# A change to a kernel

A Trainium2 kernel in raw Bass. Each change is traced through the code before it is run; then its result is given, and at the end why.

## The inputs

From the reference program:

~~~python
D_MODEL = 2048
BATCH = 1
SEQ = 256
DEPTH = 1
GRID_W = 64
CTX_LEN = 256
EPS = 1e-6
CONV_DIM = D_MODEL // 2
CONV_WIDTH = 31
SGU_DIM = D_MODEL // 2
SGU_CHUNK = 128
SGU_GROUPS = SGU_DIM // 128
NA_HEAD_DIM = 64
NA_HEADS = (D_MODEL // 2) // NA_HEAD_DIM
NA_DIM = NA_HEADS * NA_HEAD_DIM
NA_KH = 8
NA_KW = 16
N_BRANCH = 3
D_FF = 4 * D_MODEL
Q_OFF = 2 * CONV_DIM + 2 * SGU_DIM
K_OFF = Q_OFF + NA_DIM
V_OFF = K_OFF + NA_DIM
G_OFF = V_OFF + NA_DIM
IN_DIM = G_OFF + N_BRANCH * D_MODEL
NEG_INF = -1e30
DEPTH_2 = 2
DSW_HEADS = 8
DSW_HEAD_DIM = D_MODEL // 16
DSW_WIDTH = DSW_HEADS * DSW_HEAD_DIM
DSW_PATTERNS = ((128, 1), (512, 4), (2048, 16))
DSW_BLOCK = 128
GLA_HEADS = 4
GLA_DK = D_MODEL // 16
GLA_DV = D_MODEL // 8
GLA_QK_WIDTH = GLA_HEADS * GLA_DK
GLA_WIDTH = GLA_HEADS * GLA_DV
GLA_RANK = 16
GLA_TAU = 16.0
S5_WIDTH = D_MODEL // 2
S5_GROUP = 16
S5_GROUPS = S5_WIDTH // S5_GROUP
S5_STATE = 64
S5_DT_MIN = 1e-3
S5_DT_MAX = 1e-1
HGRN_HEADS = 8
CHUNK = 64
def setup_inputs(seed=0):
    out = dict(first_inputs(seed))
    for name, value in second_inputs(seed + 1).items():
        if name != "x":
            out[name + "_2"] = value
    return out
def setup_inputs(seed=0):
    import zlib
    import numpy as np
    out = dict(_drawn_inputs(seed))
    spreads = {}
    factors = {'b_in': 5.337,
     'conv_b': 8.0,
     'conv_ln_g': 3.045,
     'conv_ln_b': 8.0,
     'sgu_ln_b': 8.0,
     'na_rpb': 3.451,
     'b_o': 4.946,
     'b_ff1': 3.814,
     'b_ff2': 4.899,
     's5_b_glu_2': 3.553,
     'sgu_ln_g': 3.409}
    for name, (base, spread) in spreads.items():
        noise = np.random.default_rng([zlib.crc32(name.encode()), seed]).standard_normal(out[name].shape)
        drawn = base * np.exp(spread * noise) if base else spread * noise
        out[name] = jnp.asarray(drawn.astype(out[name].dtype))
    for name, factor in factors.items():
        out[name] = (out[name] * factor).astype(out[name].dtype)
    return out
~~~

## The kernel

This version passes the check below. Parts that the changes do not touch are left out, as marked.

~~~python
from contextlib import ExitStack, contextmanager
import numpy as np
import concourse.bass as bass
import concourse.mybir as mybir
F32 = mybir.dt.float32
I32 = mybir.dt.int32
ACT = mybir.ActivationFunctionType
ALU = mybir.AluOpType
AX_X = mybir.AxisListType.X
ds = bass.ds
P = 128
D = 2048
KT = D // P
HW = D // 2
HT = HW // P
T = 256
FF = 4 * D
EPS = 1e-6
NEG = -1e30
TAPS = 31
PAD = TAPS // 2
GRID = 64
WIN = 16
NHEAD = 16
DRS = 15
DCS = 31
PADW = 127
LEVELS = 8
TWO_PI = 6.283185307179586
ROUND = 12582912.0
A1, A2, SU, SV, WQ, WK, WV, WG = 0, 1024, 2048, 3072, 4096, 5120, 6144, 7168
PACKS = (
    (("b_in", 104), ("norm1_g", 16), ("conv_b", 8)),
    (("b_mod", 96), ("norm2_g", 16), ("b_o", 16)),
    (("b_ff1", 64), ("b_ff2", 16), ("norm_g_2", 32), ("final_g_2", 16)),
    (("c", 16), ("c_ctx", 16), ("conv_ln_g", 8), ("conv_ln_b", 8), ("sgu_ln_g", 8), ("sgu_ln_b", 8),
     ("gla_b_gate_2", 4), ("gla_norm_g_2", 8), ("s5_d_2", 8), ("s5_b_glu_2", 8), ("hgrn_norm_g_2", 8)),
    (("final_g", 16), ("hgrn_gamma_2", 16)),
)
COL = {}
for _n, _pack in enumerate(PACKS):
    _at = _n * P
    for _name, _rows in _pack:
        COL[_name] = _at
        _at += _rows
STREAM = (
    ("a2", "w_in", A2, 2, 16, 128), ("a1", "w_in", A1, 2, 16, 128),
    ("su", "w_in", SU, 2, 16, 128), ("sv", "w_in", SV, 2, 16, 128),
    ("q", "w_in", WQ, 2, 16, 128), ("k", "w_in", WK, 2, 16, 128), ("v", "w_in", WV, 2, 4, 512),
    ("gate_conv", "w_in", WG, 4, 16, 128), ("out_conv", "w_conv_out", 0, 2, 8, 256),
    ("gate_sgu", "w_in", WG + D, 4, 16, 128), ("out_sgu", "w_sgu_out", 0, 2, 8, 256),
    ("gate_att", "w_in", WG + 2 * D, 4, 2, 256), ("out_att", "w_na_out", 0, 2, 8, 256),
    ("o", "w_o", 0, 1, 16, 128), ("o_pairs", "w_o", 512, 3, 2, 256),
    ("ff1", "w_ff1", 0, 1, 16, 128), ("ff1_pairs", "w_ff1", 512, 15, 2, 256), ("ff2_pairs", "w_ff2", 0, 16, 64, 256),
# ... lines 55 to 61 stand in the diff
    ("glu", "s5_w_glu_2", 0, 1, 8, 256),
    ("cd_out", "cd_w_out_2", 0, 4, 16, 128),
)
FIRST = ("a2", "a1", "su", "sv", "q", "k", "v")
MIXED = ("gate_conv", "out_conv", "gate_sgu", "out_sgu", "gate_att", "out_att")
ROUNDS = {s[0]: s[3] for s in STREAM}
WIDE = {s[0]: s[5] // P for s in STREAM}
GLOW = 5120
def first_slot(name):
    return 2 * KT + 4 * sum(s[3] for s in STREAM[:[s[0] for s in STREAM].index(name)])
def second_layer(q):
    return q // 16, q % 16 // 2, q % 2
CHUNK_AT = (*range(16), *range(19, 38, 2), 39, 39, 39, 40, 40, 40, 42, 42, 42, 43, 43, 43, 44, 44, 44, 45, 45, 45,
            46, 46, 46, 47, 48, 48, 48, 48, 49, 49, 49, 49, 50, 50, 50, 50, 51, 51, 51, 51)
assert len(CHUNK_AT) == 64
RECUR_VALUES = {9: 0, 11: 1, 13: 2, 15: 3, 23: 4, 25: 5, 29: 6, 31: 7}
RECUR_SCORES = {6 + u: u for u in range(8)} | {20 + u: 8 + u for u in range(4)} | {26 + u: 12 + u for u in range(4)}
RECUR_SUMS = {18: 0, 33: 1}
class Count:
    def __init__(self, sem, step=1):
        self.sem, self.step, self.n, self.round, self.per = sem, step, 0, None, 0
    def up(self):
        self.n += 1
        return self.step
    def now(self, more=0):
        n = (self.n + more) * self.step
        return n if self.round is None else self.round * (self.per * self.step) + n
    def next(self):
        self.n += 1
        return self.now()
@contextmanager
def rounds(eng, n, per):
    start = {c: c.n for c in per}
    with eng.Fori(0, n) as i:
        for c, k in per.items():
            c.round, c.per = i, k
        yield i
    for c, k in per.items():
        assert c.n - start[c] == k, (c.sem, c.n - start[c], k)
        c.round, c.n = None, start[c] + n * k
def program(nc, dram, out):
    ctx = ExitStack()
    with ctx:
# ... lines 105 to 107 left out
        arena = sb("arena", [P, 41984])
# ... lines 109 to 119 left out
        s5p = sb("s5p", [P, 12, 32])
        psum = ctx.enter_context(nc.psum_tensor("psum", [P, 8, 512], F32))
        bias_rows = nc.dram_tensor("bias_rows", (NHEAD, DRS, PADW), F32).ap()
        def at(off, *shape):
            n = int(np.prod(shape))
            v = arena[:, off:off + n]
            if len(shape) == 2:
                return v.rearrange("p (a b) -> p a b", a=shape[0])
            if len(shape) == 3:
                return v.rearrange("p (a b c) -> p a b c", a=shape[0], b=shape[1])
            return v
        X = at(0, KT, T)
        H = at(4096, KT, 2 * T)
        HL = H[:, :, 0:T]
        GATE = H[:, :, T:2 * T]
        SUMSQ, SQT = at(40176, 1, T), at(40432, T)
        SUM2 = at(41456, 1, T)
        RS, MEAN, TMP = at(40688, T), at(40944, T), at(41200, 2, T)
        SGB = at(41712, P)
        WMASK = at(41840, GRID)
        XNORM, XN, CN = at(14336, 2, D), at(18432, 2, D), at(14336, 2, D)
        PACK = [at(24576 + P * n, P) for n in range(5)]
        TAPN = at(25216, HW)
        MODROW = at(26864, 2, 512)
        padrow = at(28912, 2, PADW)[0:120]
        NQ, NK = at(12288, HT, T), at(14336, HT, 2 * T)
        ATT = NQ
        NV = at(18432, 4, HW)
        PR = at(24576, 2, 2, 512)
        PT = at(33008, 2, 512)
        BIAS = at(34032, NHEAD, 6, GRID)
        MACC, CHUNK = at(34032, D), [at(36080, D), at(38128, D)]
        CV = at(22528, HT, T)
        U = at(24576, HT, T + 2 * PAD)
        ZU, ZV = at(26864, HT, T), at(28912, HT, T)
        SQ, VT = at(30960, HT, T), at(30960, 2, HW)
        MIX = at(28912, KT, T)
        SGN, WST = at(30960, HT, P), at(33008, HT, P)
        H2 = at(4096, KT, T)
        HID = at(8208, FF // P, T)
        XS, X21 = at(24592, 7, HT, P), at(13328, HT, P)
        TB, TB0 = [at(o, 4, HT, P) for o in (4096, 14352)]
        TH = [at(4096 + 2048 * e, 4, 4, P) for e in range(2)]
# ... lines 163 to 168 stand in the diff
        U2A, U2B = at(28688, 12, T), at(24592, 4, T)
        U2 = lambda k: U2A[:, k, :] if k < 12 else U2B[:, k - 12, :]
        U3, U4 = at(18432, KT, T), at(16384, KT, T)
        RSV = at(40688, 2, T)
        FG2 = gain[:, 0, :]
        LC, LMASK = at(32256, 2, T), at(32768, LEVELS, P)
        DIFF, DIFF2 = at(36080, 2, T).bitcast(I32), at(36592, 2, T).bitcast(I32)
        MASK, CNT = at(37104, 2, T), at(37616, 2, T)
        IDX, IDXF = at(38128, 3, P).bitcast(I32), at(38512, 2, P)
        S5N, S5DT = at(19216, 384), at(19600, 2)
        S5BN, S5B = at(19608, 2, 32, 16), at(20632, 1024)
        S5C, S5CI = at(21656, HT, P), at(22680, HT, P)
        S5T, CMASK, S5U = at(23704, 32, 16), at(24216, P), at(31760, 32)
        PW = at(33792, 768).rearrange("p (c l j r) -> p c l j r", c=2, l=4, r=3)
        BT, CT = at(36080, 2, HT, P), at(38128, 2, HT, P)
        BOUND = craw
        VA = at(8192, 2, HW)
        QA, KA = at(10240, HT, T), at(12288, HT, T)
        QB, KB = at(14336, 4, T), at(15360, 4, T)
        VB = at(16384, 2, HW)
        GG = at(18432, 4, T)
        GATE2 = at(19456, KT, T)
        Y = at(23552, KT, T)
        GLO = at(32000, T)
        GLW, GWG = taps.rearrange("p a b -> p (a b)"), cvec.rearrange("p a b -> p (a b)")
        GTMP = at(19456, 4, T)
        DP, PTD = at(27648, 2, 384), at(28416, 384)
        GLA = {"K": KB, "Q": QB, "V": VB, "D": GG, "F": at(24576, 1024), "A": at(23552, LEVELS, P),
               "W": [None] + [at(19456 + 1024 * l, 1024) for l in range(4)] + [at(27648 + 1024 * l, 1024)
                                                                              for l in range(4)],
               "SC": at(12288, 2, 3, P), "SQ": at(28800, HT, T)}
        SU5 = at(8192, HT, T)
        SX = [at(10240 + 8192 * h, 8192).rearrange("p (c j r m) -> p c j r m", c=2, j=16, r=4) for h in range(2)]
        ST = [at(34560, 1024), at(40944, 1024)]
        Y5 = at(26624, HT, T)
        FD, QD = at(28672, HT, T), at(30720, HT, T)
        YD = QD
        ID = at(10240, 2, HW)
        GATE3 = at(20480, KT, T)
        SIG = at(33792, HT, T)
        Y5P = at(4096, HT, T)
        KH = at(24576, HT, T)
# ... lines 211 to 215 left out
        def sem(name):
            if name not in sems:
                sems[name] = ctx.enter_context(nc.semaphore(name))
            return sems[name]
# ... lines 220 to 224 left out
        def col(name, k=0, n=1):
            return cols[:, COL[name] + k:COL[name] + k + n]
# ... lines 227 to 275 left out
        def _(pe):
# ... lines 277 to 300 left out
            def one_slot(name, x, c, s, N=T, order=None, before=None, mid=None):
                kt, width = (8, 256) if WIDE[name] == 2 else (16, P)
                w = slot(s, width)
                take(s, c)
                ks = order or range(kt)
                for m in range(WIDE[name]):
                    for j, k in enumerate(ks):
                        if mid is not None and (m, j) == ((0, 8) if WIDE[name] == 1 else (1, 0)):
                            mid()
                        if before is not None and m == 0:
                            before(k)
                        mm = pe.matmul(psum[:, s, m * N:(m + 1) * N], w[:, k, m * P:(m + 1) * P], x(k)[:, 0:N],
                                       start=(j == 0), stop=(j == kt - 1))
                        if m == j == 0:
                            leave(mm, s)
                mm.then_inc(sem(full(c, s)), n[full(c, s)].up())
            def quarters(s, f, m):
                return ring[:, s, :].rearrange("p (i f m c) -> p i f m c", f=2, m=2, c=P)[:, :, f, m]
            def pair(p, x, tb, mid=None):
                a, b, s0 = 2 * (p % 2), 2 * (p % 2) + 1, 2 * (p % 2)
                for s in (s0, s0 + 1):
                    slot(s, 2 * P)
                take(a, "dve")
                take(b, "dve")
                for o, f, m, t in ((psum[:, a, 0:P], 0, 0, 0), (psum[:, a, P:2 * P], 1, 0, 1),
                                   (psum[:, b, 3 * P:4 * P], 1, 1, 6)):
                    for j in range(HT):
                        mm = pe.matmul(o, quarters(s0 + j // 4, f, m)[:, j % 4], x(t, j), start=(j == 0),
                                       stop=(j == HT - 1))
                        if p == 0 and t == j == 0:
                            leave(mm, s0)
                            held[0] = False
                if mid is not None:
                    mid()
                pe.wait_ge(sem("weight_sums"), n["weight_sums"].next())
                for i, t, o in ((0, 3, psum[:, b, P:2 * P]), (1, 5, psum[:, b, 2 * P:3 * P]),
                                (2, 4, psum[:, a, 2 * P:3 * P]), (3, 2, psum[:, b, 0:P])):
                    for j in range(HT):
                        mm = pe.matmul(o, tb[:, i, j, :], x(t, j), start=(j == 0), stop=(j == HT - 1))
                        if i == 0 and j < 2:
                            mm.then_inc(sem(f"slot{s0 + j}_used"), 1)
                    if i == 1:
                        mm.then_inc(sem("differences_used"), n["differences_used"].up())
                    elif i == 2:
                        mm.then_inc(sem(full("dve", a)), n[full("dve", a)].up())
                    elif i == 3:
                        mm.then_inc(sem(full("dve", b)), n[full("dve", b)].up())
            def halves(x, sums):
                def of(t, j):
                    if t < 3:
                        return x[:, 2 * j + (t > 0), P * (t == 2):P * (t == 2) + P]
                    return sums[t - 3][:, j, :]
                return of
            def tiles_of(x):
                return lambda k: x[:, k, :]
            def stationary(name, x, c, N=T):
                slots(name, c, lambda i, s: one_slot(name, tiles_of(x), c, s, N))
            def beside(name, x, c, side, N=T, mid=None):
                for q in range(4 * ROUNDS[name]):
                    one_slot(name, tiles_of(x), c, q % 4, N, mid=None if mid is None else (lambda q=q: mid(q)))
# ... lines 361 to 486 left out
            for q in range(8):
                one_slot("a2", tiles_of(HL), "act", q % 4, before=modulated if q == 0 else None)
# ... lines 489 to 553 left out
            pe.wait_ge(sem("input_sums"), n["input_sums"].next())
            for p in range(8):
                pair(p, halves(HL, SG), TG)
# ... lines 557 to 559 left out
            for q in range(4):
                one_slot("o", tiles_of(MIX), "dve", q)
            pe.wait_ge(sem("input_sums"), n["input_sums"].next())
            for p in range(6):
                pair(p, halves(MIX, SG), TG)
            def mean_squares(parts, b):
                pe.wait_ge(sem("squares_ready"), n["squares_ready"].next())
                take(b, "dve")
                for m, part in enumerate(parts):
                    mm = pe.matmul(psum[:, b, m * T:(m + 1) * T], ones[:, :], part[:, 0, :], start=True, stop=True)
                mm.then_inc(sem(full("dve", b)), n[full("dve", b)].up())
            def unscaled(name, u, s):
# ... lines 572 to 576 left out
                return dict(before=last)
            def stream_unscaled(name, u, q, sums, N=T, late=0):
                kw = unscaled(name, u, q) if q == 0 else {}
                if q == late > 0:
                    sums()
                one_slot(name, u if name == "qkb" else tiles_of(u), "dve", q, N, mid=sums if q == late == 0 else None, **kw)
# ... lines 583 to 629 left out
            for q in range(4):
                stream_unscaled("ff1", U1, q, lambda: mean_squares((SUMSQ,), 4), T + 1, late=1)
            pe.wait_ge(sem("input_sums"), n["input_sums"].next())
            for p in range(30):
                pair(p, lambda t, j: XS[:, t, j, :], TB0 if p == 0 else TB)
# ... lines 635 to 709 left out
                    if t == 11:
                        head_sums(GLA["SQ"], 0, 2)
                    if 18 <= t <= 34 and t % 2 == 0:
                        if t > 18:
                            dil_values((t - 20) // 2)
                        if t < 34:
                            dil_scores((t - 18) // 2)
                    elif 18 < t < 34:
                        dil_turn((t - 19) // 2)
                return side
            def low_rank():
                n["load_glw"].n += 2
                pe.wait_ge(sem("load_glw"), n["load_glw"].now())
                take(4, "act")
                for k in range(KT):
                    mm = pe.matmul(psum[0:16, 4, 0:T], GLW[:, 16 * k:16 * k + 16], H2[:, k, :], start=(k == 0),
                                   stop=(k == KT - 1))
                mm.then_inc(sem(full("act", 4)), n[full("act", 4)].up())
            def decays():
                pe.wait_ge(sem("low_ready"), n["low_ready"].next())
                for p in range(2):
                    take(5 + p, "dve")
                    for m in range(2):
                        mm = pe.matmul(psum[:, 5 + p, m * T:(m + 1) * T],
                                       GWG[0:16, (2 * p + m) * P:(2 * p + m + 1) * P], GLO[0:16, :], start=True,
                                       stop=True)
                    mm.then_inc(sem(full("dve", 5 + p)), n[full("dve", 5 + p)].up())
            for q in range(4):
                stream_unscaled("qkb", U2, q, lambda: mean_squares((SUMSQ, SUM2), 4), late=2)
            pe.wait_ge(sem("normed"), n["normed"].next())
            for q in range(4, 8):
                one_slot("qkb", tiles_of(H2), "act", q % 4)
                if q == 4:
                    low_rank()
                elif q == 5:
                    decays()
            beside_tokens("vb", H2, "act", alone)
            beside_tokens("va", H2, "act", beside_ab(0))
            beside("qa", H2, "act", beside_ab(8))
            beside("ka", H2, "act", beside_ab(16))
            beside("gate_ab", H2, "act", beside_ab(24))
            def last_gated(k):
# ... lines 752 to 759 stand in the diff
                c = "dve" if ut < 4 else "act"
                pe.wait_ge(sem(free(c, ut % 4)), n[full(c, ut % 4)].now(1))
                for j in range(4):
                    r = slice(32 * j, 32 * j + 32)
                    take(4 + j, "act")
                    for c in range(2):
                        mm = pe.matmul(psum[:, 4 + j, c * T:(c + 1) * T], BT[r, c, ut, :], SU5[r, ut, :], start=True,
                                       stop=True)
                    mm.then_inc(sem(full("act", 4 + j)), n[full("act", 4 + j)].up())
            def s5_outputs(half):
                pe.wait_ge(sem("states_ready"), n["states_ready"].next())
                for q in range(4):
                    ut, b, o = 4 * half + q, 4 + 2 * half + q // 2, (q % 2) * T
                    if q % 2 == 0:
                        take(b, "dve")
                    for j in range(4):
                        r = slice(32 * j, 32 * j + 32)
                        for c in range(2):
                            mm = pe.matmul(psum[r, b, o:o + T], CT[:, c, ut, r],
                                           SX[half][:, c, 4 * q + j].rearrange("p r m -> p (r m)"), start=(c == 0),
                                           stop=(c == 1))
                    if q % 2 == 1:
                        mm.then_inc(sem(full("dve", b)), n[full("dve", b)].up())
            def beside_fd(q):
                if q == 0:
                    s5_inputs(7)
            def beside_qd(q):
                if q == 5:
                    s5_outputs(0)
            def beside_id(q):
                if q == 6:
                    s5_outputs(1)
            def recur(t):
                if t in RECUR_VALUES:
                    head_values(HG, RECUR_VALUES[t], 1)
                if t in RECUR_SCORES:
                    u = RECUR_SCORES[t]
                    if u % 8 == 0:
                        pe.wait_ge(sem("levels_ready"), n["levels_ready"].next())
                    level_scores(HG, u // 2, u % 2)
                if t in RECUR_SUMS:
# ... lines 801 to 807 stand in the diff
                    one_slot("u", tiles_of(H2), "act", q % 4)
                if q >= 1:
                    s5_inputs(q - 1)
            beside("fd", H2, "act", beside_fd)
            beside("qd", H2, "act", beside_qd)
            beside_tokens("id", H2, "act", beside_id)
            pe.wait_ge(sem("id_ready"), n["id_ready"].next())
            beside("gate_cd", H2, "act", lambda q: recur(2 * q + 1), mid=lambda q: recur(2 * q))
            pe.wait_ge(sem("s5_gelu"), n["s5_gelu"].next())
            beside("glu", Y5, "act", lambda q: recur(33 + 2 * q), mid=lambda q: recur(32 + 2 * q))
            def both_gated(k):
                if k == HT:
                    pe.wait_ge(sem("recur_gated"), n["recur_gated"].next())
                elif k == 0:
                    n["glu_gated"].n = 4
                    pe.wait_ge(sem("glu_gated"), n["glu_gated"].now())
            def turn_result(q):
                pe.wait_ge(sem("result_tile"), n["result_tile"].next())
                if q % 2 == 1:
                    turn([(U4[:, q - 1 + m, t * P:(t + 1) * P], (2 * t + m) * P) for t in range(2) for m in range(2)],
                         4 + (q // 2) % 2, "act")
            for q in range(16):
                one_slot("cd_out", lambda k: Y5P[:, k, :] if k < HT else YD[:, k - HT, :], "dve", q % 4,
                         order=(*range(HT, KT), *range(HT)), before=both_gated if q == 0 else None)
                if q > 0:
                    turn_result(q - 1)
            turn_result(15)
            pe.wait_ge(sem("squares_ready"), n["squares_ready"].next())
            take(6, "dve")
            for t in range(2):
                mm = pe.matmul(psum[:, 6, t:t + 1], SUMSQ[:, 0, t * P:(t + 1) * P], ones[:, 0:1], start=True, stop=True)
            mm.then_inc(sem(full("dve", 6)), n[full("dve", 6)].up())
        @block.scalar
        def _(act):
            n = Counts()
            A = act.activation
            def settled(name, banks=range(4)):
                for b in banks:
                    act.wait_ge(sem(free("act", b)), n[free("act", b)].now())
                act.sem_inc(sem(name), n[name].up())
            def begin():
                for b in range(8):
# ... lines 850 to 891 left out
            for k in range(0, KT, 2):
                b = 6 + (k // 2) % 2
                act.wait_ge(sem(full("act", b)), n[full("act", b)].next())
                A(X[:, k:k + 2, :], psum[:, b, :].rearrange("p (a t) -> p a t", a=2), ACT.Copy).then_inc(
# ... lines 896 to 905 left out
            def tiles(name, dst, func, bias=None, scale=1.0):
                def fn(i, s):
                    for m in range(WIDE[name]):
                        k = i * (4 * WIDE[name]) + (s * WIDE[name] + m)
                        kw = {} if bias is None else {"bias": bias[0][:, ds(i * (4 * WIDE[name]) + (
# ... lines 911 to 999 left out
            for p in range(8):
                act.wait_ge(sem("pair_ready"), n["pair_ready"].next())
                for m in range(2):
                    i = 4 * (p % 2) + 2 * m
                    ins = A(GATE[:, 2 * p + m, :], STAGE[:, i:i + 2, :].rearrange("p a t -> p (a t)"), ACT.Sigmoid,
                            bias=col("b_in", (WG + 2 * D) // P + 2 * p + m))
# ... lines 1006 to 1046 left out
            def hidden_pair(p):
                act.wait_ge(sem("pair_ready"), n["pair_ready"].next())
                half = [STAGE[:, 4 * (p % 2) + 2 * m:4 * (p % 2) + 2 * m + 2, :] for m in range(2)]
                for m in range(2):
                    A(half[m], half[m], ACT.Relu, bias=col("b_ff1", 4 + 2 * p + m)).then_inc(
# ... lines 1052 to 1103 left out
                        act.sem_inc(sem("gates_ready"), n["gates_ready"].up())
# ... lines 1105 to 1125 left out
                act.sem_inc(sem("gates_ready"), n["gates_ready"].up())
# ... lines 1127 to 1164 left out
        def _(pool):
# ... lines 1166 to 1197 left out
            for j in range(64):
                before = 32 + CHUNK_AT[j] - 1
                s = before % 4
                pool.wait_ge(sem(f"slot{s}_used"), before // 4 + 1 + (s == 3))
# ... lines 1202 to 1227 left out
        def _(v):
# ... lines 1229 to 1262 left out
                ins.then_inc(sem("vector_step"), n["vector_step"].up())
            def done():
                v.wait_ge(sem("vector_step"), n["vector_step"].now())
            def TT(o, a, b, op):
                step(v.tensor_tensor(o, a, b, op))
                done()
            fast = [0]
# ... lines 1270 to 1273 left out
            def pair_differences(name, p, tb):
                loaded(first_slot(name) + 2 * p, 2)
                if p >= 1:
                    n["differences_used"].n = fast[0] + p
                    v.wait_ge(sem("differences_used"), n["differences_used"].now())
                s0 = 2 * (p % 2)
                w = ring[:, s0:s0 + 2, :].rearrange("p s (i f m c) -> p (s i) f m c", f=2, m=2, c=P)
                step(v.tensor_tensor(tb[:, 0:2], w[:, :, :, 1].rearrange("p i f c -> p f i c"),
                                     w[:, :, 0].rearrange("p i m c -> p m i c"), ALU.subtract))
                done()
                return w
            def pair_sums(p, w, tb):
                if p >= 1:
                    v.wait_ge(sem(full("dve", 2 - s_of(p))), n[full("dve", 2 - s_of(p))].now(1))
                TT(tb[:, 2], w[:, :, 1, 1], tb[:, 0], ALU.subtract)
                if p >= 1:
                    v.wait_ge(sem(full("dve", 3 - s_of(p))), n[full("dve", 3 - s_of(p))].now(1))
                v.tensor_tensor(tb[:, 3], w[:, :, 1, 0], tb[:, 2], ALU.subtract).then_inc(
                    sem("weight_sums"), n["weight_sums"].up())
                v.wait_ge(sem("weight_sums"), n["weight_sums"].now())
            def s_of(p):
                return 2 * (p % 2)
            def add_products(e, a, b):
                two = lambda i, j: STAGE[:, i:j + 1:j - i, :]
                v.wait_ge(sem(full("dve", a)), n[full("dve", a)].next())
                step(v.tensor_copy(STAGE[:, 9, :], psum[:, a, 0:P]))
                done()
                v.tensor_tensor(two(4 * e, 8), over(STAGE[:, 9, :], 2),
# ... lines 1302 to 1305 left out
                TT(two(4 * e + 2, 9), over(STAGE[:, 8, :], 2), psum[:, b, P:3 * P].rearrange("p (a c) -> p a c", a=2), ALU.add)
                step(v.tensor_tensor(STAGE[:, 4 * e + 2, :], STAGE[:, 4 * e + 2, :], psum[:, b, 3 * P:4 * P], ALU.add))
                v.tensor_tensor(two(4 * e + 1, 4 * e + 3), over(STAGE[:, 9, :], 2),
# ... lines 1309 to 1312 left out
            def quarter_sums(x, o, name):
                h = [[x[:, f::2, P * t:P * t + P] for f in range(2)] for t in range(2)]
                step(v.tensor_tensor(o[0], h[1][0], h[1][1], ALU.add))
                step(v.tensor_tensor(o[2], h[0][0], h[1][0], ALU.subtract))
                done()
                TT(o[1], o[0], h[0][0], ALU.subtract)
                v.tensor_tensor(o[3], h[0][1], o[1], ALU.subtract).then_inc(sem(name), n[name].up())
                v.wait_ge(sem(name), n[name].now())
            def pairs_added(p):
                add_products(p % 2, 2 * (p % 2), 2 * (p % 2) + 1)
# ... lines 1323 to 1330 left out
            def square(x, total=SUMSQ):
                v.tensor_tensor(SQT, x, x, ALU.mult).then_inc(sem("vector_step"), n["vector_step"].up())
                v.wait_ge(sem("vector_step"), n["vector_step"].now())
                v.tensor_tensor(total[:, 0, :], total[:, 0, :], SQT, ALU.add).then_inc(
                    sem("vector_step"), n["vector_step"].up())
                v.wait_ge(sem("vector_step"), n["vector_step"].now())
            def no_squares(total=SUMSQ):
                v.memset(total, 0.0).then_inc(sem("vector_step"), n["vector_step"].up())
                v.wait_ge(sem("vector_step"), n["vector_step"].now())
# ... lines 1340 to 1349 left out
                    sem("vector_step"), n["vector_step"].up())
                v.wait_ge(sem("vector_step"), n["vector_step"].now())
# ... lines 1352 to 1354 left out
            def lead_columns(p):
                v.wait_ge(sem(full("dve", 2 + p)), n[full("dve", 2 + p)].next())
                v.tensor_tensor(mod[:, KT * p:KT * p + KT, :].rearrange("p (g m) r -> p m g r", g=4),
                                psum[:, 2 + p, 0:32].rearrange("p (m g r) -> p m g r", m=4, g=4),
                                over(col("b_mod", KT * p, KT).rearrange("p (g m) -> p m g", g=4), 2, 3), ALU.add).then_inc(
# ... lines 1360 to 1376 left out
            v.tensor_scalar(bq[:, :], col("b_in", WQ // P, HT), 0.125, None, ALU.mult).then_inc(
# ... lines 1378 to 1381 left out
            for q in range(2):
                v.scalar_tensor_tensor(out=gain[:, q, :], in0=mod[:, KT:2 * KT, q], scalar=1.0,
                                       in1=col("norm1_g", 0, KT), op0=ALU.add, op1=ALU.mult).then_inc(
                    sem("vector_step"), n["vector_step"].up())
                v.wait_ge(sem("vector_step"), n["vector_step"].now())
# ... lines 1387 to 1402 left out
            def mod_columns(i, b):
                c = 32 + KT * i
                v.wait_ge(sem(full("dve", b)), n[full("dve", b)].next())
                v.tensor_tensor(mod[:, c:c + KT, 0], psum[:, b, 0:KT], col("b_mod", c, KT), ALU.add).then_inc(
# ... lines 1407 to 1417 left out
            v.memset(U[:, :, T + PAD:T + 2 * PAD], 0.0).then_inc(sem("vector_step"), n["vector_step"].up())
            v.wait_ge(sem("vector_step"), n["vector_step"].now())
# ... lines 1420 to 1428 left out
            def tap(m):
                j, k = m // HT, m % HT
                if j == 0:
                    v.tensor_scalar(CV[:, k, :], U[:, k, 0:T], taps[:, k, 0:1], col("conv_b", k), ALU.mult,
                                    ALU.add).then_inc(sem("vector_step"), n["vector_step"].up())
                else:
                    v.wait_ge(sem("vector_step"), n["vector_step"].now(1 - HT))
                    v.scalar_tensor_tensor(out=CV[:, k, :], in0=U[:, k, j:j + T], scalar=taps[:, k, j:j + 1],
                                           in1=CV[:, k, :], op0=ALU.mult, op1=ALU.add).then_inc(
                        sem("vector_step"), n["vector_step"].up())
# ... lines 1439 to 1447 left out
            v.wait_ge(sem("vector_step"), n["vector_step"].now())
# ... lines 1449 to 1456 left out
                        sem("vector_step"), n["vector_step"].up())
                    v.wait_ge(sem("vector_step"), n["vector_step"].now())
                    v.tensor_tensor(sq, z, z, ALU.mult).then_inc(sem("squares_ready"), n["squares_ready"].up())
                return centre
            def layer_norm_scale(z, g, b_):
                finish_root(5, HW)
                v.tensor_tensor(z, z, over(RS, HT), ALU.mult).then_inc(sem("vector_step"), n["vector_step"].up())
                v.wait_ge(sem("vector_step"), n["vector_step"].now())
                for k in range(HT):
                    ins = v.tensor_scalar(z[:, k, :], z[:, k, :], col(g, k), col(b_, k), ALU.mult, ALU.add)
                ins.then_inc(sem("vector_step"), n["vector_step"].up())
                v.wait_ge(sem("vector_step"), n["vector_step"].now())
# ... lines 1469 to 1500 left out
            v.scalar_tensor_tensor(out=gain[:, 2, :], in0=mod[:, 64:64 + KT, 0], scalar=1.0, in1=col("norm2_g", 0, KT),
                                   op0=ALU.add, op1=ALU.mult).then_inc(sem("vector_step"), n["vector_step"].up())
            v.wait_ge(sem("vector_step"), n["vector_step"].now())
# ... lines 1504 to 1516 left out
                                ALU.add).then_inc(sem("vector_step"), n["vector_step"].up())
                v.wait_ge(sem("vector_step"), n["vector_step"].now())
# ... lines 1519 to 1524 left out
                v.reciprocal(small[:, 12:14], small[:, 10:12]).then_inc(sem("vector_step"), n["vector_step"].up())
                v.wait_ge(sem("vector_step"), n["vector_step"].now())
# ... lines 1527 to 1529 left out
            def attended(p):
                i, b = p // 2, p % 2
                v.wait_ge(sem(full("dve", 6)), n[full("dve", 6)].next())
                v.tensor_scalar(turned(ATT[:, i, b * P:(b + 1) * P]),
                                psum[:, 6, b * P:(b + 1) * P].rearrange("p (r c) -> p r c", c=GRID),
                                col("b_in", WV // P + i), None, ALU.add).then_inc(sem(free("dve", 6)), n[free("dve", 6)].up())
# ... lines 1536 to 1558 left out
                        v.tensor_tensor(m, m, g, ALU.add).then_inc(sem("vector_step"), n["vector_step"].up())
                        v.wait_ge(sem("vector_step"), n["vector_step"].now())
# ... lines 1561 to 1567 left out
            quarter_sums(HL, SG, "input_sums")
            def beside_out(q):
                if q == 6:
                    w = pair_differences("gate_att", 0, TG)
                    pair_sums(0, w, TG)
            branch("out_sgu", False, beside_out)
            for p in range(8):
                if p < 7:
                    w = pair_differences("gate_att", p + 1, TG)
                    pair_sums(p + 1, w, TG)
                if p >= 2:
                    v.wait_ge(sem("stage_taken"), p - 1)
                pairs_added(p)
                v.sem_inc(sem("pair_ready"), n["pair_ready"].up())
            fast[0] += 8
            branch("out_att", False, lambda q: None)
            v.sem_inc(sem("mixed"), n["mixed"].up())
            def residual(k, s, m0, bias):
                v.wait_ge(sem(full("dve", s)), n[full("dve", s)].next())
                v.tensor_scalar(TMP[:, 0, :], psum[:, s, 0:T], col(bias, k), mod[:, m0 + k, 0:1], ALU.add,
                                ALU.mult).then_inc(sem(free("dve", s)), n[free("dve", s)].up())
                v.wait_ge(sem(free("dve", s)), n[free("dve", s)].now())
                TT(X[:, k, :], X[:, k, :], TMP[:, 0, :], ALU.add)
            def gained(u, k, g, name="input_tile"):
                v.tensor_scalar(u, X[:, k, :], g, None, ALU.mult).then_inc(sem(name), n[name].up())
# ... lines 1593 to 1597 left out
            quarter_sums(MIX, SG, "input_sums")
            def mixed_tile(k, s=None):
                if s is not None:
                    residual(k, s, 32, "b_o")
                else:
                    i = 4 * (k // 2 % 2) + 2 * (k % 2)
                    o = STAGE[:, i:i + 2, :].rearrange("p a t -> p (a t)")
                    step(v.tensor_scalar(o, o, col("b_o", k), mod[:, 32 + k, 0:1], ALU.add, ALU.mult))
                    done()
                    TT(X[:, k, :], X[:, k, :], o, ALU.add)
                gained(U1[:, k, 0:T], k, gain[:, 2, k:k + 1])
            for k in range(3):
                mixed_tile(k, k)
                square(X[:, k, :])
            w = pair_differences("o_pairs", 0, TG)
            mixed_tile(3, 3)
            square(X[:, 3, :])
            pair_sums(0, w, TG)
            for p in range(6):
                if p < 5:
                    w = pair_differences("o_pairs", p + 1, TG)
                    pair_sums(p + 1, w, TG)
                pairs_added(p)
                for k in (4 + 2 * p, 5 + 2 * p):
                    mixed_tile(k)
                for k in (4 + 2 * p, 5 + 2 * p):
                    square(X[:, k, :])
            fast[0] += 6
# ... lines 1626 to 1628 left out
            TT(FG2, col("final_g", 0, KT), col("norm_g_2", 0, KT), ALU.mult)
# ... lines 1630 to 1778 left out
            def lower_bound():
                g0, g1 = col("hgrn_gamma_2", 0, HT), col("hgrn_gamma_2", HT, HT)
# ... lines 1781 to 1796 left out
            def tables(p):
# ... lines 1798 to 1826 left out
                elif p == 25:
                    TT(gain[:, 1, :], mod[:, 80:96, 0], col("b_ff2", 0, KT), ALU.mult)
                elif p in (26, 27):
                    k = HT * (p - 26)
                    TT(X[:, k:k + HT, :], X[:, k:k + HT, :], over(gain[:, 1, k:k + HT], T, 2), ALU.add)
# ... lines 1832 to 1844 left out
            def input_sums():
# ... lines 1846 to 1849 left out
                v.tensor_tensor(XS[:, 6], XS[:, 1], XS[:, 4], ALU.subtract).then_inc(
                    sem("input_sums"), n["input_sums"].up())
                v.wait_ge(sem("input_sums"), n["input_sums"].now())
# ... lines 1853 to 1887 left out
            input_sums()
            w = pair_differences("ff1_pairs", 0, TB0)
            hidden(3, 3)
            pair_sums(0, w, TB0)
            for p in range(30):
                if p < 29:
                    w = pair_differences("ff1_pairs", p + 1, TB)
                    pair_sums(p + 1, w, TB)
                else:
# ... lines 1897 to 1900 left out
                    n["differences_used"].n = fast[0] + p + 1
# ... lines 1902 to 1905 left out
                pairs_added(p)
                v.sem_inc(sem("pair_ready"), n["pair_ready"].up())
                tables(p)
            fast[0] += 30
# ... lines 1910 to 1916 left out
            def second_residual(k):
                o = STAGE[:, 2 * (k % 4):2 * (k % 4) + 2, :]
                step(v.scalar_tensor_tensor(out=X[:, k, :].rearrange("p (a c) -> p a c", a=2), in0=o,
                                            scalar=mod[:, 80 + k, 0:1],
                                            in1=X[:, k, :].rearrange("p (a c) -> p a c", a=2), op0=ALU.mult, op1=ALU.add))
                done()
                gained(U2(k), k, FG2[:, k:k + 1])
            def second_squares(k):
                square(X[:, k, :])
                step(v.tensor_scalar(TMP[:, 0, :], X[:, k, :], col("final_g", k), None, ALU.mult))
                done()
                square(TMP[:, 0, :], SUM2)
# ... lines 1929 to 1973 left out
            for k in range(KT):
                step(v.scalar_tensor_tensor(out=X[:, k, :], in0=X[:, k, :], scalar=col("final_g", k), in1=RSV[:, 0, :],
# ... lines 1976 to 1988 left out
                        v.wait_ge(sem("vector_step"), n["vector_step"].now(-1))
# ... lines 1990 to 2031 left out
            def head_scale(y, sq, each, name, k0):
# ... lines 2033 to 2035 left out
                for h in range(4):
                    for e in range(each):
                        k = h * each + e
                        step(v.scalar_tensor_tensor(out=y[:, k, :], in0=y[:, k, :], scalar=col(name, k0 + k),
                                                    in1=sq[:, h, :], op0=ALU.mult, op1=ALU.mult))
                done()
            for p in range(2):
# ... lines 2043 to 2045 left out
                for m in range(2):
                    step(v.tensor_scalar(g[:, m, :], x[:, m, :], col("gla_b_gate_2", 2 * p + m), None, ALU.add))
# ... lines 2048 to 2063 left out
                v.wait_ge(sem(full("dve", b)), n[full("dve", b)].next())
                step(v.tensor_tensor(psum[:, b, 0:P], psum[:, b, 0:P], LC[:, 0, 0:P], ALU.add))
                step(v.tensor_tensor(psum[:, b, P:P + T], psum[:, b, P:P + T], LC[:, 1, :], ALU.add))
                done()
                v.tensor_reduce(small[:, 0:1], psum[:, b, 0:P], AX_X, ALU.max, negate=True)
                v.tensor_reduce(small[:, 1:2], psum[:, b, P:P + T], AX_X, ALU.max, negate=True).then_inc(
                    sem("scores_max"), n["scores_max"].up())
                n["exp_done"].n += 2
                v.wait_ge(sem("exp_done"), n["exp_done"].now())
                v.sem_inc(sem(free("dve", b)), n[free("dve", b)].up())
                step(v.reciprocal(small[:, 6:8], small[:, 4:6]))
                done()
                step(v.tensor_scalar(DP[:, i % 2, 0:P], DP[:, i % 2, 0:P], small[:, 6:7], None, ALU.mult))
                v.tensor_scalar(DP[:, i % 2, P:P + T], DP[:, i % 2, P:P + T], small[:, 7:8], None, ALU.mult).then_inc(
                    sem("probs_ready"), n["probs_ready"].up())
            def gate_tile(k):
                n["gates_ready"].n = k + 1
                v.wait_ge(sem("gates_ready"), n["gates_ready"].now())
                v.tensor_tensor(Y[:, k, :], Y[:, k, :], GATE2[:, k, :], ALU.mult).then_inc(
                    sem("gated"), n["gated"].up())
            gate_at = {24: 0, 25: 1, 26: 2, 27: 3, 28: 4, 30: 5, 32: 6, 34: 7}
            for t in range(40):
                if t in (3, 5, 7, 9):
                    take_values(Y[:, HT:KT, :], (t - 3) // 2, 2)
                if t < 8:
                    mask_scores(GLA, t // 2, t % 2)
                if t == 9:
                    head_squares(GLA["SQ"], Y[:, HT:KT, :])
                if t == 11:
                    head_var(GLA["SQ"][:, 0:4, :], 2 * P)
                    head_scale(Y[:, HT:KT, :], GLA["SQ"][:, 0:4, :], 2, "gla_norm_g_2", 0)
                if 18 <= t <= 34 and t % 2 == 0:
                    if t > 18:
                        take_values(Y, (t - 20) // 2, 1)
                    if t < 34:
                        dil_soften((t - 18) // 2)
                if t in gate_at:
                    gate_tile(gate_at[t])
                if t >= 32:
                    gate_tile(t - 24)
            def add_in(k, s):
                v.wait_ge(sem(full("dve", s)), n[full("dve", s)].next())
# ... lines 2106 to 2116 stand in the diff
            for q in range(4):
                v.wait_ge(sem(full("dve", q)), n[full("dve", q)].next())
                v.tensor_tensor(SU5[:, q, :], psum[:, q, 0:T], RS, ALU.mult).then_inc(
                    sem(free("dve", q)), n[free("dve", q)].up())
                v.wait_ge(sem(free("dve", q)), n[free("dve", q)].now())
                if q == 0:
                    normalised(U3, RS)
            def advance(dst, src, a, t):
                step(v.tensor_tensor(t[0], src[0], a[0], ALU.mult))
                step(v.tensor_tensor(t[1], src[1], a[1], ALU.mult))
                v.wait_ge(sem("vector_step"), n["vector_step"].now(-1))
                step(v.tensor_tensor(dst[0], dst[0], t[0], ALU.add))
                done()
                step(v.tensor_tensor(dst[0], dst[0], t[1], ALU.subtract))
                step(v.tensor_tensor(t[0], src[1], a[0], ALU.mult))
                v.wait_ge(sem("vector_step"), n["vector_step"].now(-1))
                step(v.tensor_tensor(t[1], src[0], a[1], ALU.mult))
                v.wait_ge(sem("vector_step"), n["vector_step"].now(-1))
                step(v.tensor_tensor(dst[1], dst[1], t[0], ALU.add))
                done()
                step(v.tensor_tensor(dst[1], dst[1], t[1], ALU.add))
                done()
            def scan(half):
                js = slice(16 * half, 16 * half + 16)
                x = [SX[half][:, c] for c in range(2)]
                e1 = [x[c][:, :, 3, :].rearrange("p j (m d) -> p j m d", d=4) for c in range(2)]
                e2 = [e1[c][:, :, :, 3].rearrange("p j (m d) -> p j m d", d=4) for c in range(2)]
                e3 = [e2[c][:, :, :, 3] for c in range(2)]
                pw = lambda l, r: [PW[:, c, l, js, r] for c in range(2)]
                wide = lambda a, k: [over(z, k, 2) for z in a]
                def room(a, b=None):
                    k = 16 * a * (b or 1)
                    if b is None:
                        return [ST[z][:, 0:k].rearrange("p (j a) -> p j a", j=16) for z in range(2)]
                    return [ST[z][:, 0:k].rearrange("p (j a b) -> p j a b", j=16, a=a) for z in range(2)]
                for r in range(1, 4):
                    advance([z[:, :, r, :] for z in x], [z[:, :, r - 1, :] for z in x], wide(pw(0, 0), 64), room(64))
                for r in range(1, 4):
                    advance([z[:, :, :, r] for z in e1], [z[:, :, :, r - 1] for z in e1], wide(pw(1, 0), 16), room(16))
                for r in range(1, 4):
                    advance([z[:, :, :, r] for z in e2], [z[:, :, :, r - 1] for z in e2], wide(pw(2, 0), 4), room(4))
                for r in range(1, 4):
# ... lines 2159 to 2179 left out
            for half in range(2):
                for q in range(4):
# ... lines 2182 to 2185 left out
                    step(v.scalar_tensor_tensor(
                        out=inner(Y5[:, ut, :]), in0=inner(SU5[:, ut, :]), scalar=col("s5_d_2", ut),
# ... lines 2188 to 2202 left out
                v.wait_ge(sem("gates_ready"), n["gates_ready"].now())
# ... lines 2204 to 2219 left out
                    v.wait_ge(sem("gates_ready"), n["gates_ready"].now())
# ... lines 2221 to 2229 left out
            for k in range(KT):
                add_in(k, k % 4)
                gained(U4[:, k, :], k, col("final_g_2", k), "result_tile")
                square(X[:, k, :])
# ... lines 2234 to 2245 left out
NAMES = ("x", "c", "ctx", "c_ctx", "w_mod", "b_mod", "norm1_g", "norm2_g", "w_in", "b_in", "conv_w", "conv_b",
         "conv_ln_g", "conv_ln_b", "w_conv_out", "sgu_ln_g", "sgu_ln_b", "sgu_w", "sgu_b", "w_sgu_out", "na_rpb",
         "w_na_out", "w_o", "b_o", "w_ff1", "b_ff1", "w_ff2", "b_ff2", "final_g", "norm_g_2", "final_g_2", "ab_w_in_2",
         "gla_w_gate_2", "gla_b_gate_2", "gla_norm_g_2", "ab_w_out_2", "cd_w_in_2", "s5_lam_re_2", "s5_lam_im_2",
         "s5_log_dt_2", "s5_b_re_2", "s5_b_im_2", "s5_c_re_2", "s5_c_im_2", "s5_d_2", "s5_w_glu_2", "s5_b_glu_2",
         "hgrn_gamma_2", "hgrn_norm_g_2", "cd_w_out_2")
FLAT = ("norm_g_2", "hgrn_gamma_2", "s5_d_2")
# ... lines 2253 to 2272 left out
~~~

## The check

Each version is built for the chip and then run in the instruction-level simulator with its race detector on. The run must end, and the outputs must be finite and agree with the reference within bounds. A version can fail by a data race, a semaphore race, a deadlock, NaN or inf, wrong values, a read of memory that it has not written, or a refusal by the build. The simulator fills memory that was never written with NaN and refuses most reads of bytes that still belong to an earlier tile.

## Change 1, to the kernel above

~~~diff
--- before.py
+++ after.py
@@ -55,7 +55,7 @@
     ("qkb", "ab_w_in_2", 3072, 2, 16, 128), ("vb", "ab_w_in_2", 4096, 2, 16, 128),
     ("va", "ab_w_in_2", 2048, 2, 16, 128), ("qa", "ab_w_in_2", 0, 2, 16, 128),
     ("ka", "ab_w_in_2", 1024, 2, 16, 128), ("gate_ab", "ab_w_in_2", 5136, 4, 16, 128),
-    ("ab_out", "ab_w_out_2", 0, 4, 16, 128),
+    ("ab_out", "ab_w_out_2", 0, 1, 16, 128), ("ab_pairs", "ab_w_out_2", 512, 3, 2, 256),
     ("u", "cd_w_in_2", 0, 2, 16, 128),
     ("fd", "cd_w_in_2", 2048, 2, 16, 128), ("qd", "cd_w_in_2", 1024, 2, 16, 128),
     ("id", "cd_w_in_2", 3072, 2, 16, 128), ("gate_cd", "cd_w_in_2", 4096, 4, 16, 128),
@@ -163,6 +163,7 @@
         HS = [at(24592 + 2048 * e, 4, 4, P) for e in range(2)]
         ZERO = at(31800, 2 * P).bitcast(mybir.dt.bfloat16)
         STAGE = at(34560, 10, P)
+        TA, SA = at(14336, 4, HT, P), [at(o, HT, P) for o in (22528, 28800, 29824, 30848)]
         TG, SG = at(14336, 4, HT, P), [at(18432 + 1024 * i, HT, P) for i in range(4)]
         RELU = at(34560, 4, T)
         U1 = at(4096, KT, T + 1)
@@ -752,8 +753,11 @@
                 if k == 0 or k == KT - 1:
                     n["gated"].n = KT - 1 if k == 0 else KT
                     pe.wait_ge(sem("gated"), n["gated"].now())
-            for q in range(16):
-                one_slot("ab_out", tiles_of(Y), "dve", q % 4, before=last_gated if q == 0 else None)
+            for q in range(4):
+                one_slot("ab_out", tiles_of(Y), "dve", q, before=last_gated if q == 0 else None)
+            pe.wait_ge(sem("input_sums"), n["input_sums"].next())
+            for p in range(6):
+                pair(p, halves(Y, SA), TA)
             def s5_inputs(ut):
                 if ut == 0:
                     pe.wait_ge(sem("s5_tables"), n["s5_tables"].next())
@@ -801,7 +805,7 @@
                     head_sums(HG["SQ"], 4 * RECUR_SUMS[t], 1)
             for q in range(8):
                 if q < 4:
-                    stream_unscaled("u", U3, q, lambda: mean_squares((SUMSQ,), 4))
+                    stream_unscaled("u", U3, q, lambda: mean_squares((SUMSQ,), 4), late=1)
                 else:
                     if q == 4:
                         pe.wait_ge(sem("normed"), n["normed"].next())
@@ -2106,11 +2110,33 @@
                 v.tensor_tensor(X[:, k, :], psum[:, s, 0:T], X[:, k, :], ALU.add).then_inc(
                     sem(free("dve", s)), n[free("dve", s)].up())
                 v.wait_ge(sem(free("dve", s)), n[free("dve", s)].now())
+            def added(k, s=None):
+                if s is not None:
+                    add_in(k, s)
+                else:
+                    i = 4 * (k // 2 % 2) + 2 * (k % 2)
+                    TT(X[:, k, :], X[:, k, :], STAGE[:, i:i + 2, :].rearrange("p a t -> p (a t)"), ALU.add)
+                gained(U3[:, k, :], k, col("norm_g_2", KT + k))
+            v.wait_ge(sem("gated"), n["gated"].now())
+            quarter_sums(Y, SA, "input_sums")
             no_squares()
-            for k in range(KT):
-                add_in(k, k % 4)
-                gained(U3[:, k, :], k, col("norm_g_2", KT + k))
+            for k in range(3):
+                added(k, k)
                 square(X[:, k, :])
+            w = pair_differences("ab_pairs", 0, TA)
+            added(3, 3)
+            square(X[:, 3, :])
+            pair_sums(0, w, TA)
+            for p in range(6):
+                if p < 5:
+                    w = pair_differences("ab_pairs", p + 1, TA)
+                    pair_sums(p + 1, w, TA)
+                pairs_added(p)
+                for k in (4 + 2 * p, 5 + 2 * p):
+                    added(k)
+                for k in (4 + 2 * p, 5 + 2 * p):
+                    square(X[:, k, :])
+            fast[0] += 6
             v.wait_ge(sem("input_tile"), n["input_tile"].now())
             v.sem_inc(sem("squares_ready"), n["squares_ready"].up())
             summed_root(4)
~~~

### Trace

1. Hunks in order.
 - STREAM: `ab_out` goes from 4 rounds to 1, and `ab_pairs` is added with 3 rounds, start column 512 and width 256. Ring slots are touched.
 - Views: `TA` is at 14336 and `SA` at 22528, 28800, 29824 and 30848.
 - PE: four `one_slot` calls, an `input_sums` wait and six `pair` calls. Banks 0-3, `differences_used`, `weight_sums` and `slot*_used` are touched.
 - PE "u": `late=1`, which moves the bank 4 sums.
 - Vector: `added`, a `gated` wait, `quarter_sums(Y, SA)`, six pair steps through `STAGE`, and `fast[0] += 6`.

2. Slot and column count. The old `ab_out` used 4 x 4 = 16 slots. The new streams use 4 + 12 = 16, so `first_slot("u")` does not move. Six pairs of two slots consume the 12. Columns: tiles 0-3 cover 0..511, and three rounds of 512 from 512 reach 2048. The tuple is `o_pairs` with another matrix name, and both weights are 2048 wide. The loader lines are left out.

3. Does `TA` overwrite live data? It covers 14336..18432, which holds QB (14336..15360), KB (to 16384) and VB (to 18432). KA ends at 14336 and VA lies at 8192..10240, so the dilated operands stay outside. GLA scores are taken at t < 8 and its values at t = 3, 5, 7, 9 by `take_values`, before the dilated steps. The Vector queue has therefore waited for PE results that used QB, KB and VB. The bodies of those helpers are left out, but their outputs are what `Y[:, HT:KT]` holds. The region is dead.

4. Does `SA[0]` (22528..23552) overwrite gate tiles? GATE2 covers 19456..23552, so tiles 12-15 overlap. Vector reads them in `gate_tile(12..15)` at t = 36..39. These increment `gated`, and the new `v.wait_ge(sem("gated"), n["gated"].now())` waits for all 16 completions before `quarter_sums`. That wait also covers the read of Y just written, which matters because the Trainium skill, on the Vector engine, says DRAIN does not make a same-engine read-after-write safe. The Scalar writes are ordered by `gates_ready`.

5. `SA[1..3]` cover 28800..31872. PTD is 28416..28800 and only touches the edge. GLA SQ (28800..30848) is last used by `head_scale`, which ends in `done()`. The GLA W entries end at 31744 and belong to the early scores. S5U (31760..31792) lies inside `SA[3]`, as does the first part of ZERO (31800..32056). Is either still needed? GLO at 32000 overwrites part of ZERO, before this point. S5U's uses are not printed; its place beside the other S5 setup arrays points to the table building in `tables(p)`, and QD (30720..32768) covers it later. The `scan` and `advance` lines use PW and ST, not S5U. GLO ends at 32256 and starts above 31872, and LMASK starts at 32768.

6. U3 is 18432..22528 and ends exactly where `SA[0]` starts. `gained(U3...)` therefore runs beside PE reads of Y (23552..27648), `SA` and `TA` (ends 18432) with no shared byte. The matching SG would have lain at 18432 under U3, and `SA` avoids that.

7. `STAGE` is 34560..35840. PW ends at 34560 and BT starts at 36080, so persistent tables are safe. ST[0] also starts at 34560, but `scan` writes it later on Vector, after `TT` has waited for the last STAGE read. Scalar's `hidden_pair` used STAGE in ff1 and is long past; `second_residual` also read it on Vector and ended in `done()`.

8. Tile mapping. `pairs_added(p)` fills `4*(p%2)` onward. For p = 0, k = 4 gives i = 0 and k = 5 gives i = 2. For p = 1, k = 6, 7 gives 4, 6. For p = 5, k = 14, 15 gives 4, 6. That agrees. There is no bias or modulation, matching `add_in`, so `X += product` is complete. Operands are fp32 `[P, 256]` in SBUF, both inputs on partition 0.

9. `input_sums`: PE has earlier `next()` calls for gate_att, o and ff1, and now a fourth. Vector increments in two `quarter_sums` and one `input_sums()`, and the new call is the fourth. The values match on the printed lines.

10. Pair handshake, p = 0: `pair_differences` writes TA[0:2], and `pair_sums` writes TA[2], TA[3] and increments `weight_sums`; PE waits for it before i = 0. For p = 1: Vector waits on `differences_used` at `fast[0]+1`, then `full("dve",0)` and `full("dve",1)` with `now(1)`, the increments on the last readers of TA[2] and TA[3]. For p = 5: s_of = 2, banks 0 and 1 again, pair 4's. Each buffer quarter is released before its rewrite.

11. Is `fast[0]` right? The visible additions are 8, 6 and 30, giving 44, so p = 1 waits for 45. Whether ff2 also increments `differences_used` stands in left-out PE lines, as does any matching addition after `fast[0] += 30`. If it did without one, the wait would be weak. Nothing printed shows that.

12. Deadlock order at the start: PE runs q = 0..3 on banks 0-3, then waits for `input_sums`, which Vector increments before `added(0, 0)`. PE's `take(0)` and `take(1)` need tiles 0 and 1 added; Vector does 0, 1, 2, then differences, then 3, then sums. Pair 1 takes banks 2 and 3, freed by `added(2)` and `added(3)`. `differences_used` for pair 0 needs only `weight_sums`, already given. No cycle. The same sequence stands for `o`.

13. Ring slots. Slot release comes on i = 0 matmuls, after the `weight_sums` wait, so Vector's ring reads have ended and PE's first three groups have been issued ahead. The Trainium skill, on the tensor engine, states that matmuls start and complete in program order, which orders the release after those reads. `held[0] = False` at p = 0 hands over from `one_slot`.

14. `late=1` for "u": q = 0 runs without sums, then `mean_squares` waits for `squares_ready` before q = 1. Vector increments that after the last square and `input_tile` wait, then reads bank 4 in `summed_root(4)`, and only then bank 0. PE needs nothing from banks 0-3 consumers beyond pairs 4 and 5, already freed by `pairs_added`. The increments of `input_tile` stay in k order, 16 of them. `s5_inputs` compares `free("dve", b)` with `full`; pairs add one `full` per bank, and the matching `free` is in left-out lines shared with `o_pairs`.

15. Weighing. The riskiest accesses are `SA[0]` over GATE2, closed by the new `gated` wait, and `TA` over QB/KB/VB, closed by the earlier taken values. The unseen count of `differences_used` through ff2, and S5U, remain as residual risk. The forecast is that the version passes.

Verdict before the run: it passes the check (chance of passing: 80 in 100).

### Result

The version passed the check.

## Why change 1 passed

A near version failed with a data race:

~~~text
RaceCondition: Single-core race (core 0)
READ(arena) without proper synchronization with prior op WRITE(arena) which is DVE instruction #1836, but this READ is only synchronized with DVE instructions through #1834.
Prior Instruction I-18531 : DVE TensorTensor wait:S[gates_ready]>=11 out=[dt.float32@arena_set+26112:[[41984, 128], [1, 256]]] in=[dt.float32@arena_set+26112:[[41984, 128], [1, 256]], dt.float32@arena_set+22016:[[41984, 128], [1, 256]]] op=AluOpType.mult  update:S[gated]++1
[cut]
~~~

From that version to this one:

~~~diff
--- before.py
+++ after.py
@@ -2118,4 +2118,5 @@
                     TT(X[:, k, :], X[:, k, :], STAGE[:, i:i + 2, :].rearrange("p a t -> p (a t)"), ALU.add)
                 gained(U3[:, k, :], k, col("norm_g_2", KT + k))
+            v.wait_ge(sem("gated"), n["gated"].now())
             quarter_sums(Y, SA, "input_sums")
             no_squares()
~~~

The new risk is a same-engine one. In the passing kernel only PE read `Y` after the gating, behind its own wait on `gated`. The change makes Vector read it too: `quarter_sums(Y, SA, "input_sums")` starts right after the `gate_tile` multiplies, which write `Y` and increment `gated` without a Vector wait of their own. `v.wait_ge(sem("gated"), n["gated"].now())` closes this: 16 `gate_tile` calls, so the value covers all 16 tiles.

The near version lacks only that line. Its prior op writes 26112 = 23552 + 10 x 256, tile 10 of `Y`, and reads 22016, tile 10 of `GATE2`, under `gates_ready` >= 11. The reader was synchronised with DVE only through #1834, short of #1836. The message cuts off the reader; it is likely the first read in `quarter_sums`, which takes the even tiles. The rule is in the Trainium skill's Vector page as well: DRAIN does not make a same-engine read-after-write safe.

The same line orders the reads of `GATE2` tiles 12 to 15 (22528 to 23552) before `SA[0]` overwrites them. `SA` also stays clear of `U3` (18432 to 22528) and of `Y` (23552 to 27648).

On a chip. No chip run of this version is shown, and a pass in the simulator leaves that open.

The trace in hindsight. The forecast was right. Step 4 decided it: it names both the read of `Y` and the overwrite of `GATE2`, and closes them with the new wait on `gated`, citing the DRAIN rule. Steps 2, 3, 5, 11 and 14 rested partly on left-out lines: the loader, the bodies of the GLA helpers, the uses of `S5U`, the `differences_used` count through ff2, and the `free` increments. The pass settles for the simulator that none of these broke this version; it does not show what the hidden lines contain.

To carry over. When a change makes an engine read a buffer that it wrote itself and that only another engine read before, check that a wait or an explicit drain on this engine covers its own last write before the read, and before reusing the inputs of those writes.
